# A change to a kernel

A Trainium2 kernel in Tile. Each change is traced through the code before it is run; then its result is given, and at the end why.

## The inputs

From the reference program:

~~~python
D_MODEL = 1024
BATCH = 1
SEQ = 256
DEPTH = 2
HEAD_DIM = 64
ROPE_THETA = 500000.0
ROT_DIM = HEAD_DIM // 4
BLOCK = 128
EPS = 1e-6
NEG = -1e30
DILATED_PATTERNS = ((128, 1), (512, 4), (2048, 16))
A_HEADS_PER_GROUP = 4
A_HEADS = A_HEADS_PER_GROUP * len(DILATED_PATTERNS)
A_WIDTH = A_HEADS * HEAD_DIM
A_OUT = A_HEADS_PER_GROUP * HEAD_DIM
B_HEADS = 4
B_QK_WIDTH = B_HEADS * 2 * HEAD_DIM
B_V_DIM = 2 * HEAD_DIM
B_V_WIDTH = B_HEADS * B_V_DIM
POOL_WINDOWS = (2, 4, 8, 16)
C_GROUPS = len(POOL_WINDOWS)
C_GROUP_DIM = 128
C_WIDTH = C_GROUPS * C_GROUP_DIM
N_BRANCH = 3
OFF_QA = 0
OFF_KA = OFF_QA + A_WIDTH
OFF_VA = OFF_KA + A_WIDTH
OFF_QB = OFF_VA + A_WIDTH
OFF_KB = OFF_QB + B_QK_WIDTH
OFF_VB = OFF_KB + B_QK_WIDTH
OFF_C = OFF_VB + B_V_WIDTH
OFF_G = OFF_C + C_WIDTH
IN_COLS = OFF_G + N_BRANCH * D_MODEL
D_FF = 3584
N_EXPERTS = 8
TOP_K = 2
N_DENSE = (DEPTH + 1) // 2
N_MOE = DEPTH // 2
kernel_name = "hybrid_dilated_diff_pool_moe_block"
~~~

The reference program's inputs, by name, type and shape:

~~~text
x: float32 [1, 256, 1024]
positions: int32 [1, 256]
norm1_g: float32 [2, 1024]
w_in: float32 [2, 1024, 7424]
b_gate: float32 [2, 3, 1024]
diff_lambda: float32 [2, 4, 64]
diff_subln_g: float32 [2, 128]
pool_w: float32 [2, 4, 128, 128]
pool_scale: float32 [2, 512]
w_proj_a: float32 [2, 256, 1024]
w_proj_b: float32 [2, 512, 1024]
w_proj_c: float32 [2, 512, 1024]
w_out: float32 [2, 1024, 1024]
norm2_g: float32 [2, 1024]
ffn_w_gate: float32 [1, 1024, 3584]
ffn_w_up: float32 [1, 1024, 3584]
ffn_w_down: float32 [1, 3584, 1024]
moe_router: float32 [1, 1024, 8]
moe_w_gate: float32 [1, 8, 1024, 3584]
moe_w_up: float32 [1, 8, 1024, 3584]
moe_w_down: float32 [1, 8, 3584, 1024]
final_norm_g: float32 [1024]
~~~

## The kernel

This version passes the check below. Parts that the changes do not touch are left out, as marked.

~~~python
import math
from contextlib import ExitStack, nullcontext
import numpy as np
import concourse.bass as bass
import concourse.tile as tile
from concourse import mybir
from concourse._compat import with_exitstack
F32 = mybir.dt.float32
F32R = mybir.dt.float32r
BF16 = mybir.dt.bfloat16
I32 = mybir.dt.int32
AF = mybir.ActivationFunctionType
OP = mybir.AluOpType
AX = mybir.AxisListType
T, DM, DEPTH, HD = 256, 1024, 2, 64
NT, KD = T // 128, DM // 128
# ... lines 17 to 19 left out
DFF, NE = 3584, 8
NBF = DFF // 512
BLOCKS = ((0, 1024), (1024, 1024), (2048, 1024), (3072, 512))
# ... lines 23 to 25 left out
PI = math.pi
def _constants():
    parts, off = [], {}
    def put(name, a):
        off[name] = (sum(p.shape[1] for p in parts), a.shape[1])
        parts.append(np.ascontiguousarray(a, dtype=np.float32))
    i = np.arange(128)
    put("ident", np.eye(128))
    q = np.arange(T)[:, None]
    k = np.arange(T)[None, :]
    for g, (w, d) in enumerate(DIL):
        ok = (q >= k) & ((q - k) % d == 0) & ((q - k) // d <= w // d)
        m = np.where(ok, 0.0, NEG)
        put(f"mask{g}", np.concatenate([m[:128, :128], m[128:]], axis=1))
    m = np.where(q >= k, 0.0, NEG)
    put("mask3", np.concatenate([m[:128, :128], m[128:]], axis=1))
    s = np.arange(T)[:, None]
    t = np.arange(T)[None, :]
    for g, w in enumerate(POOL_WINDOWS):
# ... lines 45 to 51 stand in the diff
    put("low", np.tile((np.arange(NE)[None, :] < np.arange(NE)[:, None]).reshape(1, -1), (128, 1)))
    put("inv", np.tile(500000.0 ** (-np.arange(0, 16, 2) / 16.0), (128, 1)))
    return np.concatenate(parts, axis=1), off
def _two_pi_parts(n, bits):
    parts, rest = [], 2 * PI
    for _ in range(n):
        e = math.floor(math.log2(rest)) - bits + 1
        c = math.floor(rest / 2.0 ** e) * 2.0 ** e
        parts.append(c)
        rest -= c
    return parts + [rest]
# ... lines 63 to 70 left out
def trunk(ctx: ExitStack, tc: tile.TileContext, coff, cst, x, positions, norm1_g, w_in, b_gate, diff_lambda,
          diff_subln_g, pool_w, pool_scale, w_proj_a, w_proj_b, w_proj_c, w_out, norm2_g,
          ffn_w_gate, ffn_w_up, ffn_w_down, moe_router, moe_w_gate, moe_w_up, moe_w_down,
          final_norm_g, out):
    nc = tc.nc
    ACT, DVE, TEN = mybir.EngineType.Activation, mybir.EngineType.DVE, mybir.EngineType.PE
    V, S, G, PE = nc.vector, nc.scalar, nc.gpsimd, nc.tensor
    WARM = (4, 7, 3, 8)
    RA, RB, WA, WB, LROPE, LC, TAB, LBT = 3, 3, 1, 2, 2, 2, 2, 1
    CAPS = {"tmp": 4, "P": 6, "PT": 3, "A": 2, "B": 2}
    AHEAD, AHEAD2 = 4, 3
    NRAW, NRAW2, NRAW3, NPAIR = 3, 5, 2, 3
    cp = ctx.enter_context(tc.tile_pool(name="const", bufs=1))
    wp = ctx.enter_context(tc.tile_pool(name="weights", bufs=1))
    sp = ctx.enter_context(tc.tile_pool(name="state", bufs=1))
    pp_cm = [tc.tile_pool(name="psum", bufs=4, space=bass.MemoryType.PSUM)]
# ... lines 87 to 94 left out
    plan, halves = [], []
    def by_tiles(src):
        return src.rearrange("(k p) c -> p k c", p=128)
    def by_rows(src):
        return src.rearrange("(p k) c -> p k c", p=128)
    def use_views(views, fn, wide=False, expert=None, source=None):
        plan.append(("w", [len(raws)], fn))
        raws.append(views)
        experts.append(expert)
        sources.append(source)
        n = sum(v.shape[1] * v.shape[2] for v in views)
        step = n if wide else 1024
        halves.extend((len(raws) - 1, o, step) for o in range(0, n, step))
        first.append(len(halves) - n // step)
    def use(src, fn):
        use_views([by_tiles(src)], fn)
    def use_group(srcs, fn):
# ... lines 112 to 115 left out
        plan.append(("g", ids, fn))
    def do(fn, *a):
        plan.append(("f", fn, a))
    raws, first, experts, sources = [], [], [], []
    raw_t, conv_t = {}, {}
    st = {"dma": 0, "conv": 0, "hi": 0, "rate": 2, "half": 0}
    rings = []
    def pump(limit=1 << 30):
        while st["dma"] < min(len(raws), limit):
            u = st["dma"]
            ring = next((q for q in rings if q[3] < q[2]), None)
            if ring is None:
# ... lines 128 to 141 left out
        if ring[1] == "hTl":
            rings.remove(ring)
        ring[3] -= 1
        pump()
    def unless_few(engine, e):
        if e is None or "few" not in R:
# ... lines 148 to 156 stand in the diff
            u, o, n = halves[st["hi"]]
            if o == 0:
                st["wh"] = converted("wh")
            hi = st["wh"][:, o:o + n]
            with unless_few(ACT, experts[u]):
                S.activation(hi, raw_t[u][0][:, o:o + n], AF.Copy)
            conv_t[st["hi"]] = hi
            st["hi"] += 1
    def convert(upto):
        while st["conv"] < min(upto, len(halves)):
            j = st["conv"]
            u, o, n = halves[j]
# ... lines 169 to 171 left out
            if o == 0:
                st["wl"] = converted("wl")
            lo = st["wl"][:, o:o + n]
            raw = raw_t[u][0][:, o:o + n]
            with unless_few(DVE, experts[u]):
                V.tensor_tensor(lo, raw, hi.bitcast(F32), op=OP.subtract)
            conv_t[j] = [t.rearrange("p (k c) -> p k c", c=c) for t in (hi, lo, raw)[:2 if experts[u] is None else 3]]
            st["conv"] += 1
            if experts[u] is None and (j + 1 == len(halves) or halves[j + 1][0] != u):
# ... lines 181 to 184 left out
    def add_bg(name, gen, prio=5):
        it = [name, gen, prio, 0, None, {}, {}]
        bg.append(it)
        bg.sort(key=lambda t: t[2])
        advance(it)
# ... lines 190 to 196 left out
    def allowed(it, rush=False):
        if it[4] is not None and not it[4]() or not rush and it[3] > st["half"]:
            return False
        return all(n + sum(o[5].get(k, 0) for o in bg if o is not it) <= CAPS[k] for k, n in it[6].items())
# ... lines 201 to 208 left out
        return any(it[0].startswith(pre) for it in bg)
    def finish_bg(name=""):
        while pending(name):
            it = next((it for it in bg if it[0].startswith(name) and allowed(it, True)), None)
            if it is None:
                it = next(it for it in bg if allowed(it, True))
# ... lines 215 to 221 stand in the diff
                op[1](*op[2])
                continue
            js = [j for u in op[1] for j in range(first[u], first[u + 1] if u + 1 < len(first) else len(halves))]
            if op[0] == "w":
                for h, j in enumerate(js):
                    convert(j + ahead(j))
                    op[2](h, *conv_t.pop(j))
                    if experts[halves[j][0]] is not None:
                        let_go(halves[j][0])
                    step_bg()
            else:
                def get(n):
                    convert(js[n] + 1)
                    return conv_t[js[n]]
                op[2](get, js[0])
# ... lines 237 to 239 left out
        for q in (plan, halves, raws, first, experts, sources):
            q.clear()
        st.update(dma=0, conv=0, hi=0)
    def mm3(ps, xh, xl, wh, wl, start, stop):
        PE.matmul(ps, xh, wl, start=start, stop=False)
        PE.matmul(ps, xh, wh, start=False, stop=False)
        PE.matmul(ps, xl, wh, start=False, stop=stop)
    def split(hi, lo, src, scale=None):
        split_hi(hi, src, scale)
        split_lo(hi, lo, src, scale)
    def split_hi(hi, src, scale):
        S.activation(hi, src, AF.Copy, scale=1.0 if scale is None else scale)
    def split_lo(hi, lo, src, scale):
        if scale is None:
            V.tensor_tensor(lo, src, hi.bitcast(F32), op=OP.subtract)
        else:
            V.scalar_tensor_tensor(lo, src, scale, hi.bitcast(F32), op0=OP.mult, op1=OP.subtract)
    def const(name, lo=0, hi=None):
        o, n = coff[name]
        return cst[:, o + lo:o + (n if hi is None else hi)]
    def load_const(name, pool=None):
        t = (pool or cp).tile([128, coff[name][1]], F32, tag=name, name=name)
        nc.sync.dma_start(t, const(name))
        return t
    xt = [sp.tile([128, DM], F32, tag=f"x{i}", name=f"x{i}") for i in range(NT)]
    def bcast(src, n, tag, bufs=1, pool=None):
        t = (pool or sp).tile([128, n], F32, tag=tag, name=tag, bufs=bufs)
        nc.sync.dma_start(t, bass.AP(tensor=src.tensor, offset=src.offset, ap=[[0, 128], [1, n]]))
        return t
    def gain(src):
        return bcast(src, DM, "gain")
    junk = cp.tile([128, 256], BF16, tag="junk", name="junk")
    V.memset(junk, 0.0)
    def warm(n):
        p = tmp()
        for _ in range(2 * n):
            PE.matmul(p[:, :256], junk[:, :128], junk, start=True, stop=True)
    def small(n, name, dt=F32, bufs=2):
        return sp.tile([128, n], dt, tag=name, name=name, bufs=bufs)
    def rsqrt(ssq, n, mean, mul=1.0, step=lambda: None):
        v = small(n, f"rv{n}")
        V.tensor_scalar(v, ssq[:, 0:n], -0.5 / mean, -0.5 * EPS, op0=OP.mult, op1=OP.add)
        step()
        r = small(n, f"rr{n}")
        V.tensor_scalar(r.bitcast(I32), v.bitcast(I32), -0.5, float(0x5f3759df - 2 ** 30 - 2 ** 22), op0=OP.mult, op1=OP.add)
        step()
        a = small(n, f"ra{n}")
        for it in range(3):
# ... lines 288 to 291 left out
            V.scalar_tensor_tensor(r, a, 1.5, r, op0=OP.add, op1=OP.mult)
# ... lines 293 to 296 left out
    def columns(src, name):
        t = small(KD, name, bufs=1)
        nc.sync.dma_start(t, src.rearrange("(k p) -> p k", p=128))
        return [t[:, k:k + 1] for k in range(KD)]
    def gained(i, n):
        if n == 0:
            st["y", i] = sp.tile([128, DM], F32, tag="nat", name="nat", bufs=2)
        c = slice(n * 512, (n + 1) * 512)
        V.tensor_tensor(st["y", i][:, c], xt[i][:, c], st["gb"][:, c], op=OP.mult)
    def add(i, n, ps):
        c = slice(n * 512, (n + 1) * 512)
        V.tensor_tensor(xt[i][:, c], xt[i][:, c], ps[n][i], op=OP.add)
    def squares(i, n):
# ... lines 310 to 312 left out
        S.activation(st["sq"], xt[i][:, n * 512:(n + 1) * 512], AF.Square,
                     accum_out=st["ssq"][:, n * 2 + i:n * 2 + i + 1])
    def inv_rms(step=lambda: None):
        q = st["ssq"]
        V.tensor_tensor(q[:, 0:2], q[:, 0:2], q[:, 2:4], op=OP.add)
# ... lines 318 to 321 left out
    def transposed(y, i, dst, k0, scale=None, bank=tmp):
        p = bank()
        for k in range(4):
            PE.transpose(p[:, k * 128:(k + 1) * 128], y[:, k * 128:(k + 1) * 128], ident)
        n = 1 if isinstance(scale, list) else min(4, dst.per)
        parts = []
        for k in range(0, 4, n):
            hi, lo = dst.dest(k0 + k, n, i)
            parts.append((hi, lo, p[:, k * 128:(k + n) * 128].rearrange("p (k t) -> p k t", k=n),
                          scale[k0 + k] if n == 1 else scale))
        for hi, lo, src, sc in parts:
            split_hi(hi, src, sc)
        for hi, lo, src, sc in parts:
            split_lo(hi, lo, src, sc)
    def new_hT():
        return Cols([[sp.tile([128, KD, T], F32R, tag=t, name=t) for t in ("hTh", "hTl")]], KD)
    def pieces(pool, tag, bufs, n):
        return Cols([[pool.tile([128, 2, T], F32R, tag=tag, name="cols", bufs=bufs) for _ in range(2)]
                     for _ in range(n // 2)], 2)
    def begin_T(i, bank=tmp, halves=(0, 1), raw=False, scale=None):
        if i == 0:
            st["hT"] = st["new"]()
        for h in halves:
            transposed((xt[i] if raw else st["y", i])[:, h * 512:(h + 1) * 512], i, st["hT"], h * 4, scale, bank)
    def last_group(ps, mm, route=False):
        def fn(get, j):
# ... lines 348 to 381 left out
    def first_group(ps, bank, start=False, func=None):
# ... lines 383 to 421 left out
        for hi, lo in hs:
# ... lines 423 to 477 left out
    def mixer(l):
        L = {}
        lam_init = 0.8 - 0.6 * math.exp(-0.3 * l)
        def mt(shape, tag, bufs=1, dt=F32):
# ... lines 482 to 582 left out
        def mask_max(p, mask, m0, m1):
            P = mt([128, 384], "P", 6)
# ... lines 585 to 600 left out
        def attn_a(h):
# ... lines 602 to 612 left out
            P = [mask_max(ps[g], masks[g], m[:, g:g + 1], m[:, 3 + g:4 + g]) for g in range(3)]
# ... lines 614 to 647 left out
            for i in range(NT):
                dst = L["oa"][:, i, h * 64:(h + 1) * 64]
                for g in range(3):
                    src = o[:, i * 192 + g * 64:i * 192 + (g + 1) * 64]
# ... lines 652 to 697 left out
        def attn_b(h):
# ... lines 699 to 707 left out
            P = [mask_max(ps[c], masks[3], m[:, 2 * c:2 * c + 1], m[:, 2 * c + 1:2 * c + 2]) for c in range(2)]
# ... lines 709 to 794 left out
                        V.scalar_tensor_tensor(t, t, 1.0, state["ps"][i], op0=OP.add, op1=OP.mult)
# ... lines 796 to 803 left out
        for b in range(3):
            z_block(b * 512, 512, ev_qk("qa", b))
            if b == 0:
                do(loads)
                do(lambda: add_bg("lam", lam(), 1))
# ... lines 809 to 814 left out
        def start_a():
            for h in range(4):
                add_bg(f"A{h}", attn_a(h), 3)
            add_bg("Atail", attn_a_tail(), 3)
            st["rate"] = RA
        def start_b():
            for h in range(4):
                add_bg(f"B{h}", attn_b(h), 4)
            add_bg("Btail", attn_b_tail(), 4)
# ... lines 824 to 829 left out
        do(lambda: add_bg("C", pool_c(), 2))
# ... lines 831 to 833 left out
        for j, (n, g) in enumerate(order):
            if j == 3:
                do(finish_bg, "C")
# ... lines 837 to 839 left out
        do(finish_bg, "A")
# ... lines 841 to 843 left out
        do(finish_bg)
# ... lines 845 to 863 left out
        do(lambda: Wp.__setitem__(slice(0, 2), [W[0], W[1]]))
        if l == 0:
            do(lambda: st.update(new=lambda: pieces(mp, "qk", 10, KD)))
# ... lines 867 to 869 left out
    def ffn(wg, wu, wd):
        F = {}
        def gate_up(key, w, b, mid=None):
            state = {"k": 0}
            def fn(h, hi, lo):
                if state["k"] == 0:
                    bank = acc if key == "g" and b == 1 else tmp
                    F[key] = [bank(), bank()]
                k0 = state["k"]
                for i in range(NT):
                    group_mm(F[key][i], st["hT"], [(hi, lo)], k0, i, k0 == 0, k0 + 2 == KD)
                state["k"] += 2
            for kk in range(2):
                use(w[kk * 512:(kk + 1) * 512, b * 512:(b + 1) * 512], fn)
                if kk == 0 and mid is not None:
                    do(*mid)
        def act(b):
            F["a"] = []
            for i in range(NT):
                s = mp.tile([128, 512], F32, tag="gate", name="gate", bufs=12)
                S.activation(s, F["g"][i], AF.Silu, scale=of(st["r"], i))
                a = mp.tile([128, 512], F32, tag="gate", name="gate", bufs=12)
                V.scalar_tensor_tensor(a, F["u"][i], of(st["r"], i), s, op0=OP.mult, op1=OP.mult)
                F["a"].append(a)
        def aT(b):
            F["aT", b] = pieces(mp, "gate", 12, 4)
            for i in range(NT):
                transposed(F["a"][i], i, F["aT", b], 0)
        def down(b, mid=None):
            for n in range(2):
                if n and mid is not None:
                    do(*mid)
                def fn(h, hi, lo, n=n):
                    if b == 0 and h == 0:
                        F["y", n] = [acc(), acc()]
                    for i in range(NT):
                        group_mm(F["y", n][i], F["aT", b], [(hi, lo)], h * 2, i, b == 0 and h == 0, False)
                use(wd[b * 512:(b + 1) * 512, n * 512:(n + 1) * 512], fn)
# ... lines 908 to 912 left out
        use_group([wg[kk * 512:(kk + 1) * 512, 0:512] for kk in range(2)], first_group(gs, acc, func=AF.Silu))
        for b in range(NBF):
            if b == 1:
                do(lambda: st.update(gb=gain(norm1_g[1])))
            if b:
                gate_up("g", wg, b, (aT, b - 1))
            gate_up("u", wu, b)
            do(act, b)
            if b:
                down(b - 1, (aT, b) if b == NBF - 1 else None)
        b = NBF - 1
        Y = [None, None]
        do(lambda: Y.__setitem__(slice(0, 2), [F["y", 0], F["y", 1]]))
        do(lambda: st.update(new=new_hT))
        def mm(i, n, hs):
            group_mm(Y[n][i], F["aT", b], hs[2 * n:2 * n + 2], 0, i, False, True)
        use_group([wd[b * 512:(b + 1) * 512, n * 512:(n + 1) * 512] for n in range(2)], last_group(Y, mm))
    def router_loads():
# ... lines 931 to 937 stand in the diff
        w = R["wr"].rearrange("p (k e) -> p k e", e=NE)
        for k in range(KD):
            V.tensor_scalar(w[:, k], w[:, k], R["g"][k], None, op0=OP.mult)
        split(R["r"][:, :, 0], R["r"][:, :, 1], w)
        tri = cp.tile([128, 128], BF16, tag="trib", name="trib")
        V.tensor_copy(tri, R["tri"])
        R["tri"] = tri
        R["one"] = cp.tile([128, 128], BF16, tag="oneb", name="oneb")
        V.memset(R["one"], 1.0)
    def open_ring():
        mpa_cm.__exit__(None, None, None)
        E["cm1"] = tc.tile_pool(name="ring", bufs=1, side="right")
        rings.append([E["cm1"].__enter__(), "raw2", NRAW2, 0])
        pump()
    def open_moe():
# ... lines 953 to 955 left out
        hT = Cols([[E["p"].tile([128, KD, T], F32R, tag="raw3", name="h2T", bufs=NRAW3) for _ in range(2)]], KD)
        st["new"] = lambda: hT
        E["ring"] = [E["p"], "raw3", NRAW3, 2]
        rings.append(E["ring"])
        pump()
    def route(j0):
        low, trib, oneb = R["low"], R["tri"], R["one"]
        selb = ep.tile([128, NT, NE], BF16, tag="selb", name="selb")
        gate = ep.tile([128, NT, NE], F32, tag="gates", name="gates")
        posm = ep.tile([128, NT, NE], F32, tag="posm", name="posm")
        sel, lg, rank = (ep.tile([128, NT, NE], F32, tag=n, name=n) for n in ("sel", "lg", "rank"))
        lgp = tmp()
        def logits(i):
            for k in range(KD):
                for j, x in enumerate(st["hT"].at(k, i)):
                    PE.matmul(lgp[:, i * 16:i * 16 + 16], x, R["r"][:, k].rearrange("p a e -> p (a e)"),
                              start=k == 0 and j == 0, stop=k == KD - 1 and j == 1)
        def top2():
# ... lines 974 to 976 left out
            V.tensor_tensor(lg, lg, p[:, :, 1], op=OP.add)
            yield
            rows = lg[:, :, None, :].to_broadcast([128, NT, NE, NE])
            cols = lg[:, :, :, None].to_broadcast([128, NT, NE, NE])
            gt = ep.tile([128, NT, NE, NE], F32, tag="P0", name="gt")
            ge = ep.tile([128, NT, NE, NE], F32, tag="P1", name="ge")
            V.tensor_tensor(ge, rows, cols, op=OP.is_equal)
            V.tensor_tensor(gt, rows, cols, op=OP.is_gt)
            for i in range(NT):
                V.tensor_tensor(ge[:, i], ge[:, i], low.rearrange("p (a b) -> p a b", a=NE), op=OP.mult)
            yield
            V.tensor_tensor(gt, gt, ge, op=OP.add)
            yield
            V.tensor_reduce(rank, gt, axis=AX.X, op=OP.add)
# ... lines 991 to 995 left out
        begin_T(1, halves=(1,), raw=True)
# ... lines 997 to 1007 left out
        PE.matmul(pos_p[:, 0:NE], trib, selb[:, 0], start=True, stop=True)
        PE.matmul(pos_p[:, NE:2 * NE], oneb, selb[:, 0], start=True, stop=False)
        PE.matmul(pos_p[:, NE:2 * NE], trib, selb[:, 1], start=False, stop=True)
        PE.matmul(cnt_p[:, 0:NE], oneb, selb[:, 0], start=True, stop=False)
        PE.matmul(cnt_p[:, 0:NE], oneb, selb[:, 1], start=False, stop=True)
        warm(WARM[2])
        convert_hi(j0 + NPAIR - 1)
        V.scalar_tensor_tensor(posm.rearrange("p i e -> p (i e)"), pos_p[:, :NT * NE], 1.0,
                               sel.rearrange("p i e -> p (i e)"), op0=OP.add, op1=OP.mult)
        R["h"] = [st["y", i] for i in range(NT)]
        R["gate"], R["posm"], R["lg"], R["sel"], R["r"] = gate, posm, lg, sel, st["r"]
        R["nS"] = ep.tile([128, NE], F32, tag="nS", name="nS")
        R["cnts"] = ep.tile([128, NE], F32, tag="cnts", name="cnts")
        V.tensor_scalar(R["nS"], cnt_p[:, 0:NE], 64.5, -1.0, op0=OP.is_lt, op1=OP.mult)
        V.tensor_copy(R["cnts"], cnt_p[:, 0:NE])
    def scale_h():
        for i in range(NT):
            for n in range(2):
# ... lines 1026 to 1032 stand in the diff
        R["cnt"] = small(1, "cnti", I32, bufs=1)
        V.tensor_copy(R["cnt"], mx)
    def order():
        few = small(NE, "ofew", bufs=1)
        V.tensor_scalar(few, R["nS"], -1.0, None, op0=OP.mult)
        t = ep.tile([128, NE, NE], F32, tag="PT", name="ord")
        key, p = small(NE, "okey", bufs=1), small(NE, "oplace", bufs=1)
        def rows(v):
# ... lines 1041 to 1043 left out
        V.tensor_tensor(t, rows(few), cols(few), op=OP.is_equal)
        V.tensor_tensor(t, t, R["low"].rearrange("p (a b) -> p a b", a=NE), op=OP.mult)
        V.tensor_reduce(key, t, axis=AX.X, op=OP.add)
        V.tensor_scalar(p, few, few[:, 0:1], 0.5, op0=OP.not_equal, op1=OP.mult)
        V.tensor_tensor(key, key, p, op=OP.add)
        V.tensor_tensor(t, rows(key), cols(key), op=OP.is_lt)
        V.tensor_reduce(p, t, axis=AX.X, op=OP.add)
        per = R["per"] = ep.tile([128, NE, NE], F32, tag="per", name="per")
        V.tensor_tensor(per, rows(p), cols(R["num"]), op=OP.is_equal)
        def placed(name, v):
            d = small(NE, name, bufs=1)
            V.tensor_tensor(t, per, rows(v), op=OP.mult)
            V.tensor_reduce(d, t, axis=AX.X, op=OP.add)
            return d
        few = placed("fews", few)
        V.memset(few[:, NE - 1:NE], 0.0)
        w = small(NE, "sw", bufs=1)
        V.tensor_tensor(w, few, R["pow"], op=OP.mult)
        m = small(1, "sm", bufs=1)
        V.tensor_reduce(m, w, axis=AX.X, op=OP.add)
        R["mask"] = small(1, "si", I32, bufs=1)
        V.tensor_copy(R["mask"], m)
        R["fews"] = few
        R["nums"] = small(NE, "ids", I32, bufs=1)
        V.tensor_copy(R["nums"], placed("idf", R["num"]))
    def by_place():
        posm = ep.tile([128, NT, NE], F32, tag="poss", name="poss")
        t = ep.tile([128, NE, NE], F32, tag="PT", name="ord")
        for i in range(NT):
            V.tensor_tensor(t, R["per"], R["posm"][:, i, None, :].to_broadcast([128, NE, NE]), op=OP.mult)
            V.tensor_reduce(posm[:, i], t, axis=AX.X, op=OP.add)
        R["posm"] = posm
        R["posu"] = ep.tile([128, NT, NE], F32, tag="posu", name="posu")
# ... lines 1077 to 1084 stand in the diff
        R["idx"] = nc.values_load_multi_w_load_instructions(R["nums"][0:1, :], engines=(mybir.EngineType.SP,), min_val=0,
                                                            max_val=NE - 1)[1]
    def gates():
        lg, sel, gate, r = R["lg"], R["sel"], R["gate"], R["r"]
        m = small(NT, "gm")
        V.tensor_reduce(m, lg, axis=AX.X, op=OP.max)
        V.scalar_tensor_tensor(m, m, -1.0, r[:, 0:NT], op0=OP.mult, op1=OP.mult)
        yield
        ex = small(NT * NE, "gex").rearrange("p (i e) -> p i e", i=NT)
        for i in range(NT):
            S.activation(ex[:, i], lg[:, i], AF.Exp, bias=of(m, i), scale=of(r, i))
        table(AF.Silu)
        yield
        V.tensor_tensor(ex, ex, sel, op=OP.mult)
        d = small(NT, "gd")
        V.tensor_reduce(d, ex, axis=AX.X, op=OP.add)
        V.reciprocal(d, d)
        V.tensor_tensor(ex, ex, d[:, :, None].to_broadcast([128, NT, NE]), op=OP.mult)
        t = ep.tile([128, NE, NE], F32, tag="PT", name="ord")
        for i in range(NT):
            V.tensor_tensor(t, R["per"], ex[:, i, None, :].to_broadcast([128, NE, NE]), op=OP.mult)
            V.tensor_reduce(gate[:, i], t, axis=AX.X, op=OP.add)
    def open_psum():
        pp_cm[0].__exit__(None, None, None)
        pp_cm[0] = tc.tile_pool(name="psum2", bufs=2, space=bass.MemoryType.PSUM, reuse_waits="tile")
# ... lines 1110 to 1120 stand in the diff
        def one_hot(e, r=None):
            X = R.setdefault(e, {})
# ... lines 1123 to 1140 stand in the diff
                    middle()
                p = tmp()
                for k in range(4):
                    kk = q * 4 + k
                    for i in range(NT):
# ... lines 1146 to 1165 stand in the diff
            V.tensor_copy(X["sg"], p[:, T:T + 1])
# ... lines 1167 to 1176 stand in the diff
                    if not f:
                        for o in range(0, n, 512):
                            w = slice(o, o + 512)
                            mm3(ps[:, cols.start + o:cols.start + o + 512], x[0][:, k], x[1][:, k], hi[:, kk, w], lo[:, kk, w],
                                fst, lst)
                        continue
                    q, c = at(k) if at else (k, 0)
                    w = x[2][:, q, c:c + 64]
                    for o in range(0, n, 2 * g):
                        for j in range(2):
                            PE.matmul(ps[j * 64:j * 64 + 64, cols.start + o:cols.start + o + g], w,
                                      raw[:, kk, o + j * g:o + j * g + g], start=fst, stop=lst)
        def from_expert(view, w, e, fn):
            return (view(w[e]), fn, True, None if base or e == NE - 1 else e,
                    (lambda: view(w[R["idx"][e]])) if e or base else None)
        def gate_up(e, key, w, b, after):
            c0, n = BLOCKS[b]
            rows = 2048 * 128 // n
            nu = DM // rows
            for u in range(nu):
                def fn(h, hi, lo, raw=None, u=u):
                    if u == 0:
                        R[e][key] = gu()
                    products(e, R[e][key][:, 0:n], R[e]["xg"], u * rows // 128, hi, lo, raw, slice(0, n), u == 0, u == nu - 1, n // 2)
                use_views(*from_expert(lambda m, u=u: [by_tiles(m[u * rows:(u + 1) * rows, c0:c0 + n])], w, e, fn))
                for f in after.get(u, ()):
                    do(*f)
# ... lines 1204 to 1218 stand in the diff
            X["aT", b] = [t[:, 0], t[:, 1], x]
# ... lines 1220 to 1233 stand in the diff
            nu = n // 256
# ... lines 1235 to 1250 stand in the diff
                                                           for q in range(2)], wd, e, fn))
                else:
                    use_views(*from_expert(lambda m, u=u: [by_rows(m[c0 + u * 256:c0 + u * 256 + 256, :])], wd, e, fn))
                for f in after.get(u, ()):
                    do(*f)
        def scale(e, n):
# ... lines 1257 to 1263 stand in the diff
            t = slice(i * 128, (i + 1) * 128)
            for f in few(e):
                if not f:
                    each = [(slice(0, 128), n, slice(0, 512))]
                else:
                    each = [(slice(n * 64, n * 64 + 64), 0, slice(0, 512))]
                for r, m, c in each:
                    for j in range(2):
                        PE.matmul(p[:, c], X["PT"][r, t], X["ys"][r, j, m, 0:c.stop - c.start], start=j == 0, stop=j == 1)
            return p
        def add_rows(n, i, p):
            V.tensor_tensor(xt[i][:, n * 512:(n + 1) * 512], xt[i][:, n * 512:(n + 1) * 512], p, op=OP.add)
        def combine(e):
            for n in range(2):
                scale(e, n)
                yield
            for n in range(2):
                for i in range(NT):
                    yield
                    add_rows(n, i, scatter(e, n, i))
        def last(e):
            ps = [scatter(e, 0, i) for i in range(NT)]
            scale(e, 1)
            for i in range(NT):
# ... lines 1288 to 1296 stand in the diff
            do(lambda: convert(here + NPAIR - 1))
            do(order)
        do(gather, 0, flags if base == 0 else None)
        if base == 0:
            do(by_place)
            do(names)
            do(lambda: convert(here + NPAIR))
            do(lambda: add_bg("gates", gates()))
            do(lambda: add_bg("h2", scale_h(), 4))
            do(count)
# ... lines 1307 to 1330 stand in the diff
        down(*seq[-1], {0: [(scale, e, 0)]})
        do(last, e)
    mp_cm = tc.tile_pool(name="mix", bufs=1)
    mp = mp_cm.__enter__()
    mpa_cm = tc.tile_pool(name="attn", bufs=1, side="right")
    mpa = mpa_cm.__enter__()
    masks = []
    for g in range(4):
        masks.append(mpa.tile([128, 384], F32, tag=f"mask{g}", name=f"mask{g}"))
    R, E = {}, {}
# ... lines 1341 to 1343 left out
    ep = Late()
    def begin():
        table(AF.Copy)
        warm(WARM[0])
        st.update(new=new_hT)
        begin_T(0, raw=True, scale=g_cols)
# ... lines 1350 to 1355 left out
    do(route, len(halves))
    moe(0, moe_w_gate[0], moe_w_up[0], moe_w_down[0])
    rings.append([wp, "raw", NRAW, 0])
    nc.sync.dma_start(xt[0], x[0, 0:128])
    ident = load_const("ident")
# ... lines 1361 to 1363 left out
    inv = load_const("inv")
# ... lines 1365 to 1369 left out
    most = nc.values_load(R["cnt"][0:1, 0:1], min_val=0, max_val=T)
    with tc.If(most > 128):
# ... lines 1372 to 1376 left out
    ys = [sp.tile([128, DM], F32, tag="nat", name="nat", bufs=2) for _ in range(NT)]
    for n in range(2):
        c = slice(n * 512, (n + 1) * 512)
        G.tensor_tensor(ys[1][:, c], xt[1][:, c], st["gb"][:, c], op=OP.mult)
    for n in range(2):
        c = slice(n * 512, (n + 1) * 512)
        S.activation(ys[0][:, c], xt[0][:, c], AF.Square, accum_out=ssq[:, n * 2:n * 2 + 1])
        V.tensor_tensor_reduce(junk2, xt[1][:, c], xt[1][:, c], 1.0, 0.0, op0=OP.mult, op1=OP.add,
                               accum_out=ssq[:, n * 2 + 1:n * 2 + 2])
    V.tensor_tensor(ssq[:, 0:2], ssq[:, 0:2], ssq[:, 2:4], op=OP.add)
    r = rsqrt(ssq, NT, DM)
    for n in range(2):
        c = slice(n * 512, (n + 1) * 512)
        V.scalar_tensor_tensor(ys[0][:, c], xt[0][:, c], r[:, 0:1], st["gb"][:, c], op0=OP.mult, op1=OP.mult)
        S.activation(ys[1][:, c], ys[1][:, c], AF.Copy, scale=r[:, 1:2])
        for i in range(NT):
            nc.sync.dma_start(out[0, i * 128:(i + 1) * 128, c], ys[i][:, c])
# ... lines 1394 to 1396 left out
_INS = ["x", "positions", "norm1_g", "w_in", "b_gate", "diff_lambda", "diff_subln_g", "pool_w", "pool_scale",
        "w_proj_a", "w_proj_b", "w_proj_c", "w_out", "norm2_g", "ffn_w_gate", "ffn_w_up", "ffn_w_down",
        "moe_router", "moe_w_gate", "moe_w_up", "moe_w_down", "final_norm_g"]
def kernel(**inputs):
# ... lines 1401 to 1403 left out
    arrays, args = {}, []
    cst, coff = _constants()
    for name in _INS:
        a = np.ascontiguousarray(inputs[name])
        arrays[f"in_{name}"] = a
        args.append(nc.dram_tensor(f"in_{name}", a.shape, mybir.dt.from_np(a.dtype), kind="ExternalInput").ap())
    arrays["in_const"] = cst
    c = nc.dram_tensor("in_const", cst.shape, mybir.dt.from_np(cst.dtype), kind="ExternalInput").ap()
    args.append(nc.dram_tensor("out_x", (1, T, DM), F32, kind="ExternalOutput").ap())
    with tile.TileContext(nc) as tc:
        trunk(tc, coff, c, *args)
    r = run_bass_kernel_spmd(nc, [arrays], core_ids=[0])
    return r.results[0]["out_x"]
~~~

## The check

Each version is built for the chip and then run in the instruction-level simulator with its race detector on. The run must end, and the outputs must be finite and agree with the reference within bounds. A version can fail by a data race, a semaphore race, a deadlock, NaN or inf, wrong values, a read of memory that it has not written, or a refusal by the build. The simulator fills memory that was never written with NaN and refuses most reads of bytes that still belong to an earlier tile. Tile gives a tile its slot at its first write; tiles of one tag take their slots in the order in which the code first writes them, while other ready work may be reordered; a deadlock over slots is found when the kernel is built.

## Change 1, to the kernel above

~~~diff
--- before.py
+++ after.py
@@ -45,7 +45,7 @@
         cnt = np.minimum(t + 1, w).astype(np.float32)
         b = np.where((s <= t) & (s > t - w), np.float32(1) / cnt, np.float32(0)) - (s == t)
         put(f"band{g}", np.concatenate([b[:128], b[128:, 128:]], axis=1))
-    put("iota", np.tile(np.arange(1, 257), (128, 1)))
+    put("iota", np.tile(np.arange(1, 129), (128, 1)))
     put("tri", i[:, None] < i[None, :])
     put("num", np.tile(np.arange(NE), (128, 1)))
     put("pow", np.tile(2.0 ** np.arange(NE), (128, 1)))
@@ -148,9 +148,6 @@
             return nullcontext()
         return tc.If((R["few"][engine] & (1 << e)) == 0)
     def converted(tag):
-        st[tag, "n"] = st.get((tag, "n"), -1) + 1
-        if "few" in R and st[tag, "n"] % 4 == 3:
-            return ep.tile([128, 2048], F32R, tag=tag, name=tag, bufs=1)
         return wp.tile([128, 2048], F32R, tag=tag, name=tag, bufs=NPAIR)
     def convert_hi(upto):
         while st["hi"] < min(upto, len(halves)):
@@ -215,7 +212,7 @@
             advance(it)
             st["half"] += 1
     def ahead(j):
-        return AHEAD if halves[j][2] == 1024 else AHEAD2 if "few" not in R else AHEAD2 + 1
+        return AHEAD if halves[j][2] == 1024 else AHEAD2
     def run_plan():
         for op in plan:
             if op[0] == "f":
@@ -931,7 +928,8 @@
         R["wr"] = small(KD * NE, "wr", bufs=1)
         nc.sync.dma_start(R["wr"].rearrange("p (k e) -> p k e", e=NE), moe_router[0].rearrange("(k p) e -> p k e", p=128))
         R["g"] = columns(norm2_g[1], "gT")
-        for n in ("tri", "low", "iota", "pow", "num"):
+        R["tri"] = load_const("tri", mpa)
+        for n in ("low", "iota", "pow", "num"):
             R[n] = load_const(n)
     def router_consts():
         R["r"] = cp.tile([128, KD, 2, NE], F32R, tag="rr", name="rr")
@@ -1026,7 +1024,6 @@
                 y = R["h"][i][:, n * 512:(n + 1) * 512]
                 S.activation(y, y, AF.Copy, scale=of(R["r"], i))
                 yield
-        st["gb"] = gain(final_norm_g)
     def count():
         mx = small(1, "cmax", bufs=1)
         V.tensor_reduce(mx, R["cnts"], axis=AX.X, op=OP.max)
@@ -1077,8 +1074,6 @@
         for i in range(NT):
             V.scalar_tensor_tensor(R["posu"][:, i], R["fews"], 64.0, posm[:, i], op0=OP.mult, op1=OP.add)
     def flags():
-        for n in ("wh", "wl"):
-            st[n, "n"] = 2
         R["few"] = {n: nc.values_load_multi_w_load_instructions(R["mask"][0:1, :], engines=(n,), min_val=0, max_val=255)[1][0]
                     for n in (ACT, DVE, TEN)}
     def names():
@@ -1110,11 +1105,11 @@
         pp[0] = pp_cm[0].__enter__()
         CAPS["tmp"] = 2
     def moe(base, wg, wu, wd):
-        def few(e):
+        def few(e, engine=TEN):
             if base or e == NE - 1:
                 yield False
                 return
-            with tc.If((R["few"][TEN] & (1 << e)) == 0) as c:
+            with tc.If((R["few"][engine] & (1 << e)) == 0) as c:
                 yield False
             with c.Else():
                 yield True
@@ -1123,18 +1118,19 @@
             X["P"] = [ep.tile([128, 128], F32, tag=f"P{i}", name=f"P{i}") for i in range(NT)]
             for i in range(NT):
                 args = (None, OP.is_equal) if r is None else (of(r, i), OP.is_equal, OP.mult)
-                V.tensor_scalar(X["P"][i], R["iota"][:, base:base + 128], R["posm"][:, i, e:e + 1], *args)
+                V.tensor_scalar(X["P"][i], R["iota"], R["posm"][:, i, e:e + 1], *args)
         def one_hot2(e):
             X = R[e]
-            X["P"] = [ep.tile([128, 128], F32, tag=f"P{i}", name=f"P{i}") for i in range(NT)]
+            X["Q"] = [ep.tile([128, 128], F32, tag=f"Q{i}", name=f"Q{i}") for i in range(NT)]
             for i in range(NT):
                 for h, pos in enumerate((R["posm"], R["posm"] if base else R["posu"])):
-                    V.tensor_scalar(X["P"][i][:, h * 64:h * 64 + 64], R["iota"][:, base + h * 64:base + h * 64 + 64],
+                    V.tensor_scalar(X["Q"][i][:, h * 64:h * 64 + 64], R["iota"][:, h * 64:h * 64 + 64],
                                     pos[:, i, e:e + 1], None, OP.is_equal)
         def gather(e, middle=None):
             X = R[e]
-            xg = sp.tile([128, 2, KD, 128], F32R, tag="hTh", name="xg")
-            x = ep.tile([128, KD, 128], F32, tag="xf", name="xf", bufs=1)
+            pool, tag, tagx = (sp, "hTh", "gain") if e % 2 == 0 else (ep, "xg", "xf")
+            xg = pool.tile([128, 2, KD, 128], F32R, tag=tag, name="xg", bufs=1)
+            x = None if base or e == NE - 1 else pool.tile([128, KD, 128], F32, tag=tagx, name="xf", bufs=1)
             X["xg"] = [xg[:, 0], xg[:, 1], x]
             for q in range(2):
                 if q and middle:
@@ -1146,20 +1142,26 @@
                         PE.matmul(p[:, k * 128:(k + 1) * 128], R["h"][i][:, kk * 128:(kk + 1) * 128], X["P"][i],
                                   start=i == 0, stop=i == NT - 1)
                 c = slice(q * 4, q * 4 + 4)
-                parts(e, *(t[:, c] for t in X["xg"]), p.rearrange("p (k s) -> p k s", k=4))
+                parts(e, *(t if t is None else t[:, c] for t in X["xg"]), p.rearrange("p (k s) -> p k s", k=4))
         def parts(e, hi, lo, x, src):
-            split_hi(hi, src, None)
-            if not base and e < NE - 1:
+            if "few" not in R:
+                split_hi(hi, src, None)
                 S.activation(x, src, AF.Copy)
-            split_lo(hi, lo, src, None)
+                split_lo(hi, lo, src, None)
+                return
+            for f in few(e, ACT):
+                S.activation(x if f else hi, src, AF.Copy)
+            for f in few(e, DVE):
+                if not f:
+                    split_lo(hi, lo, src, None)
         def slots2(e):
             yield ready(1, lambda: not pending("gates"), tmp=1)
             X = R[e]
             p = tmp()
             for i in range(NT):
-                PE.transpose(p[:, i * 128:(i + 1) * 128], X["P"][i], ident)
+                PE.transpose(p[:, i * 128:(i + 1) * 128], X["Q"][i], ident)
             for i in range(NT):
-                PE.matmul(p[:, T:T + 1], X["P"][i], R["gate"][:, i, e:e + 1], start=i == 0, stop=i == NT - 1)
+                PE.matmul(p[:, T:T + 1], X["Q"][i], R["gate"][:, i, e:e + 1], start=i == 0, stop=i == NT - 1)
             X["PT"] = ep.tile([128, T], F32R, tag="PT", name="PT")
             S.activation(X["PT"], p[:, :T], AF.Copy)
             X["sg"] = small(1, "slotg")
@@ -1167,10 +1169,6 @@
         def products(e, ps, x, k0, hi, lo, raw, cols, start, stop, g, at=None):
             nk, n = hi.shape[1], cols.stop - cols.start
             for f in few(e):
-                if f and start:
-                    for o in range(0, n, 256):
-                        if o % (2 * g) >= g:
-                            PE.matmul(ps[:, o:o + 256], junk[:, :128], junk, start=True, stop=True)
                 for kk in range(nk):
                     k = k0 + kk
                     fst, lst = start and kk == 0, stop and kk == nk - 1
@@ -1204,15 +1202,19 @@
         def silu(e, b):
             X, n = R[e], BLOCKS[b][1]
             X["s"] = ep.tile([128, 1024], F32, tag="s", name="s", bufs=1)
-            S.activation(X["s"][:, :n], X["g"][:, :n], AF.Silu)
+            for f in few(e, ACT):
+                c = slice(0, n // 2 if f else n)
+                S.activation(X["s"][:, c], X["g"][:, c], AF.Silu)
         def times_up(e, b):
             X, n = R[e], BLOCKS[b][1]
-            V.tensor_tensor(X["s"][:, :n], X["s"][:, :n], X["u"][:, :n], op=OP.mult)
+            for f in few(e, DVE):
+                c = slice(0, n // 2 if f else n)
+                V.tensor_tensor(X["s"][:, c], X["s"][:, c], X["u"][:, c], op=OP.mult)
         def aT(e, b):
             X, n = R[e], BLOCKS[b][1]
             if (e, b) == seq[-1]:
                 t = sp.tile([128, 2, 8, 128], F32R, tag="hTh", name="aT")
-                x = ep.tile([128, KD, 128], F32, tag="xf", name="af", bufs=1)
+                x = None
             else:
                 t = ep.tile([128, 2, 8, 128], F32R, tag="aT", name="aT", bufs=1)
                 x = ep.tile([128, 4, 128], F32, tag="af", name="af", bufs=1)
@@ -1220,14 +1222,19 @@
             rows = X["s"].rearrange("p (u q k) -> p u k q", k=2, q=128)
             for q in range(0, n // 128, 4):
                 p = tmp()
-                for k in range(4):
-                    PE.transpose(p[:, k * 128:(k + 1) * 128], rows[:, (q + k) // 2, (q + k) % 2], ident)
+                m = 0 if q else n // 256
+                for f in few(e):
+                    for k in range(m if f else 4):
+                        PE.transpose(p[:, k * 128:(k + 1) * 128], rows[:, (q + k) // 2, (q + k) % 2], ident)
                 src = p.rearrange("p (k s) -> p k s", k=4)
-                split_hi(t[:, 0, q:q + 4], src, None)
-                if not q and not base and e < NE - 1:
-                    m = n // 256
-                    S.activation(x[:, 0:m], src[:, 0:m], AF.Copy)
-                split_lo(t[:, 0, q:q + 4], t[:, 1, q:q + 4], src, None)
+                for f in few(e, ACT):
+                    if not f:
+                        split_hi(t[:, 0, q:q + 4], src, None)
+                    elif m:
+                        S.activation(x[:, 0:m], src[:, 0:m], AF.Copy)
+                for f in few(e, DVE):
+                    if not f:
+                        split_lo(t[:, 0, q:q + 4], t[:, 1, q:q + 4], src, None)
         def down(e, b, after):
             c0, n = BLOCKS[b]
             last = (e, b) == (NE - 1, len(BLOCKS) - 1)
@@ -1235,16 +1242,16 @@
             for u in range(nu):
                 def fn(h, hi, lo, raw=None, u=u):
                     X = R[e]
-                    if b == 0 and u == 0:
+                    if b % 2 == 0 and u == 0:
                         X["y"] = pp[0].tile([128, 1024], F32, tag="y", name="y", bufs=1)
-                    end = b == len(BLOCKS) - 1
+                    end = b % 2 == 1
                     m = n // 256
                     def at(k):
                         return k % m, k // m * 64
                     if last:
                         products(e, X["y"], X["aT", b], 0, hi, lo, raw, slice(u * 512, u * 512 + 512), False, True, 512, at)
                     else:
-                        products(e, X["y"], X["aT", b], u * 2, hi, lo, raw, slice(0, 1024), b == 0 and u == 0,
+                        products(e, X["y"], X["aT", b], u * 2, hi, lo, raw, slice(0, 1024), b % 2 == 0 and u == 0,
                                  end and u == nu - 1, 512, at)
                 if last:
                     use_views(*from_expert(lambda m, u=u: [by_rows(m[c0 + q * 256:c0 + q * 256 + 256, u * 512:u * 512 + 512])
@@ -1257,7 +1264,25 @@
             X = R[e]
             if n == 0:
                 X["ys"] = sp.tile([128, 2, 2, 512], F32R, tag="hTl", name="ys")
-            split(X["ys"][:, 0, n], X["ys"][:, 1, n], X["y"][:, n * 512:n * 512 + 512], X["sg"])
+            y = X["part"][:, n * 512:n * 512 + 512]
+            for f in few(e, DVE) if n else (False,):
+                if not f:
+                    V.tensor_tensor(y, y, X["y"][:, n * 512:n * 512 + 512], op=OP.add)
+            for f in few(e, ACT) if n else (False,):
+                if not f:
+                    split_hi(X["ys"][:, 0, n], y, X["sg"])
+            for f in few(e, DVE) if n else (False,):
+                if not f:
+                    split_lo(X["ys"][:, 0, n], X["ys"][:, 1, n], y, X["sg"])
+        def part(e):
+            X = R[e]
+            X["part"] = ep.tile([128, 1024], F32, tag="part", name="part", bufs=2)
+            for n in range(2):
+                yield
+                c = slice(n * 512, n * 512 + 512)
+                for f in few(e, ACT) if n else (False,):
+                    if not f:
+                        S.activation(X["part"][:, c], X["y"][:, c], AF.Copy)
         def scatter(e, n, i):
             X = R[e]
             p = tmp()
@@ -1288,9 +1313,10 @@
                 add_rows(0, i, ps[i])
             for i in range(NT):
                 add_rows(1, i, scatter(e, 1, i))
-        nb = len(BLOCKS)
-        seq = [(e, b) for e in range(NE) for b in range(nb)]
+        seq = [(2 * p + q, 2 * h + b) for p in range(NE // 2) for h in range(2) for q in range(2) for b in range(2)]
         here = len(halves)
+        if base:
+            do(lambda: V.tensor_scalar(R["posm"], R["posm"], float(-base), None, op0=OP.add))
         do(lambda: one_hot(0, R["r"] if base == 0 else None))
         if base == 0:
             do(open_psum)
@@ -1307,24 +1333,40 @@
         for j, (e, b) in enumerate(seq):
             n = BLOCKS[b][1]
             nu = n // 256
-            gate_up(e, "g", wg, b, {1: [(aT, *seq[j - 1])]} if j else {})
+            e0, b0 = seq[j - 1] if j else (None, None)
+            new = seq[j + 1][0] if j + 1 < len(seq) and seq[j + 1][1] == 0 else None
+            gate_up(e, "g", wg, b, {1: [(aT, e0, b0)]} if j else {})
             gate_up(e, "u", wu, b, {0: [(silu, e, b)]})
-            if b == 1:
+            if b == 2:
                 do(one_hot2, e)
-            if b == 2:
-                do(lambda e=e: add_bg("slots", slots2(e)))
-            more = e + 1 < NE
-            if b == nb - 1 and more:
-                do(one_hot, e + 1)
+            slots = (lambda e=e: add_bg("slots", slots2(e)),)
+            if (e % 2, b) == (0, 3):
+                do(*slots)
+            if j == len(seq) - 4 and base == 0:
+                do(lambda: st.update(gb=gain(final_norm_g)))
+            if new is not None:
+                if j == 1:
+                    do(finish_bg)
+                do(one_hot, new)
             if j:
                 after = {0: [(times_up, e, b)], 1: []}
-                if b == nb - 1:
-                    after[1].append((gather, e + 1) if more else (aT, e, b))
-                down(*seq[j - 1], after)
-                if b == 0:
-                    do(lambda e=e: add_bg(f"S{e}", combine(e - 1)))
-                if b == 1:
+                if new is not None:
+                    after[1].append((gather, new))
+                if j == len(seq) - 1:
+                    after[0] += [(finish_bg,), slots]
+                    after[1].append((aT, e, b))
+                if b0 in (0, 2):
+                    do(finish_bg, "part")
+                down(e0, b0, after)
+                if b0 == 1:
+                    do(lambda e0=e0: add_bg("part", part(e0), 3))
+                if b0 == 3:
+                    do(finish_bg, "slots")
+                    do(lambda e0=e0: add_bg(f"S{e0}", combine(e0)))
+                elif j > 1 and seq[j - 2][1] == 3:
                     do(finish_bg)
+                if (e % 2, b) == (1, 3) and j < len(seq) - 1:
+                    do(*slots)
             else:
                 do(times_up, e, b)
         e = NE - 1
~~~

### Trace

1. Hunks in order.
- `iota` shrinks to 128 columns (1..128).
- `converted` loses the `ep` slot; `wh`/`wl` come from `wp`, bufs `NPAIR` = 3.
- `ahead` for wide halves becomes `AHEAD2` = 3.
- `tri` loads into `mpa`.
- `gain(final_norm_g)` leaves `scale_h`.
- `flags` drops the counters.
- `few` takes an engine.
- `one_hot` reads all of `iota`; `one_hot2` writes new tags `Q0`, `Q1`.
- `gather`: even e uses `sp` tags `hTh` and `gain`, odd e uses `ep` tags `xg` and `xf`; `parts` branches per engine.
- `slots2` reads `X["Q"]`.
- `products` loses the junk matmuls.
- `silu`, `times_up`, `aT` handle half the columns in the few arm.
- `down`: a new PSUM tile `y` at b = 0 and b = 2.
- `scale` adds `X["y"]` into `X["part"]`; new `part`, tag `part`, bufs 2.
- `seq` interleaves expert pairs; `posm` is shifted by `-base`; the schedule is rewritten.

2. Weight slots. `convert(j + ahead(j))` converts indices below j + 3. That leaves j, j+1, j+2 live, three slots for bufs 3. The earlier count, j + 4, matched three `wp` slots plus one `ep` slot.

3. `tri` and `iota`. `router_consts` copies `R["tri"]` into `trib` in `cp`; its call relative to `open_ring`, which closes `mpa`, is left out. With base = 128, `posm - 128` compared to 1..128 selects the same slots as the old slice `iota[:, 128:256]`, and unselected entries become -128, matching nothing.

4. Removed junk matmuls. They filled `ps` columns the few arm leaves unwritten. With n = 1024 and g = 512, the few arm writes columns 0:512 on partitions 0:64 and 64:128. Readers in that arm: `silu` and `times_up` take `slice(0, n // 2)`. `aT` with q = 0 has m = 4 and transposes `rows[:, 0..1, 0..1]`, columns below 512; q = 4 has m = 0 and does nothing. For n = 512, g = 256, m = 2: `rows[:, 0, 0..1]` covers columns 0:256, exactly what was written. `part` and `scale` skip n = 1 when few. No printed reader touches the unwritten half.

5. New `parts`. ACT writes `hi` in the many arm and `x` in the few arm; `products` reads `x[0]`, `x[1]` or `x[2]` under the same mask bit on TEN. For e = 7 or base, `few` yields False only and `x` = None is never used. The branch `"few" not in R` serves the first half of `gather(0)`, where `x` exists. Tiles such as `xg`, `xf`, `aT` and `af` are now first written inside one arm only; the Trainium skill does not say how the builder treats that, so it stays a build risk.

6. The sequence: j0 (0,0), j1 (0,1), j2 (1,0), j3 (1,1), j4 (0,2), j5 (0,3), j6 (1,2), j7 (1,3), j8 (2,0) … j28 (6,2), j29 (6,3), j30 (7,2), j31 (7,3). `down(e0, b0)` runs one trip late. The tile `y`, bufs 1, is created at j1 (e0, b0), j3 (e1, b0), j5 (e0, b2), j7 (e1, b2).
- `part(0)` starts at j2 and is finished at j3 by `finish_bg("part")` before `down(1,0)`. `part(1)` starts at j4 and is finished at j5.
- `combine(0)` starts after `down(0,3)` at j6. At j7, `finish_bg("part")` does not cover "S0", and `down(1,2)` creates a new `y`. Can `scale(0, 1)` be traced after that first write? `add_bg` calls `advance` at once, tracing `scale(0, 0)`; `scale(0, 1)` follows at a later `step_bg`, and `gate_up` at j7 makes eight (n = 512 gives rows = 512, nu = 2, so four). Both scales therefore likely precede the new `y`; `advance` is left out.

7. Tags `gain` and `hTh`. `xf` of e0 takes tag `gain` (4096 B, as before) while `st["gb"]` from the norm holds it; its readers `gained` come earlier. `xf(2)` is written at j7 after the last reader `gate_up(0, ·, 3)` at j5. `gain(final_norm_g)` comes at j28, in the base = 0 pass, but `xf(6)` is still read in the few arm of `gate_up(6, ·, 3)` at j29. The new gb is a DMA on `nc.sync`, which waits for the slot, and weight loads for j29 are issued from a queue left out. If they sit behind it on SP, a cycle forms: gb waits on j29 matmuls, which wait on weights. A deadlock is possible, not shown. `aT(7,3)` takes `hTh` at j31, after `xg(6)`'s last read at j29.

8. The rewritten `scale`. The loops read `for f in few(e, ACT) if n else (False,)`. The three bodies are: add `X["y"]` into `part`, `split_hi`, `split_lo`, each running for n = 0 always and for n = 1 in the many arm. `X["part"]` was written by `part(e)`: n = 0 always, n = 1 in the many arm. VectorE's add has one PSUM input, which is legal. In the few arm partitions 0:64 hold output columns 0:512 and 64:128 hold 512:1024, matching `scatter`.

9. Start flag of the last block. `products(..., False, True, 512, at)` for (7,3) continues the `y` opened by `down(7,2)` at j31 with `b % 2 == 0 and u == 0`. `mm3` sets start per 512 columns, one bank each. The Trainium skill, PSUM — Partial Sum Buffer, states that the first-matmul flag clears written-bits per bank and quadrant; the few arm's two halves lie in different quadrants. Accumulation is intact.

10. Slots order. `one_hot2(0)` at j4 and `one_hot2(1)` at j6 share `Q0`/`Q1`; `slots2(0)` starts at j5 and is finished after `down(0,3)` at j6, later than `one_hot2(1)`. Is it traced before? It needs `tmp=1` and "gates" done (finished at j1); eight `step_bg` calls at j6's `gate_up` precede `one_hot2`, with the bufs of `ep` left out. `slots2(1)` at the end of j7 writes tag `PT` after `finish_bg` completes `combine(0)`, since `seq[5][1] == 3`. At j31, `(finish_bg,)` precedes `slots`, so `combine(6)` is done; whether `slots2(7)` has run before `do(scale, 7, 0)` rests on `advance` and `step_bg` during j31's `down`, which has three more units.

11. Space. New `ep` tags: `xg` 8192 B, `part` 8192 B, `Q` 1024 B or more; removed: `wh` and `wl` 16384 B, and `iota` plus `tri` 1024 B from `cp`. Growth is near zero; the total cannot be formed.

12. Weighing. No fault is certain on every schedule. The possible ones, in order: a build deadlock over the `gain` slot (step 7), builder handling of arm-only first writes (step 5), space. The riskiest new access is the few arm's read of the half-written `ps`, closed by `c = slice(0, n // 2 if f else n)` and `range(m if f else 4)`. The version is expected to pass, with modest confidence.

Verdict before the run: it passes the check (chance of passing: 52 in 100).

### Result

The version passed the check. It also gave the right result on a Trainium2 chip.

## Why change 1 passed

A near version read memory that it had not written, or went out of bounds:

~~~text
RuntimeError: Attempt to read data for psum tensor gu_6691 (id: 298) accessed memory that's potentially conflicting with
  - tmp_6419 (line 92, id: 291)
  - tmp_6490 (line 92, id: 294)
~~~

From that version to this one (the hunks that bear on the fault; one other is left out):

~~~diff
--- before.py
+++ after.py
@@ -1106,9 +1106,9 @@
         CAPS["tmp"] = 2
     def moe(base, wg, wu, wd):
-        def few(e):
+        def few(e, engine=TEN):
             if base or e == NE - 1:
                 yield False
                 return
-            with tc.If((R["few"][TEN] & (1 << e)) == 0) as c:
+            with tc.If((R["few"][engine] & (1 << e)) == 0) as c:
                 yield False
             with c.Else():
@@ -1197,8 +1203,12 @@
             X, n = R[e], BLOCKS[b][1]
             X["s"] = ep.tile([128, 1024], F32, tag="s", name="s", bufs=1)
-            S.activation(X["s"][:, :n], X["g"][:, :n], AF.Silu)
+            for f in few(e, ACT):
+                c = slice(0, n // 2 if f else n)
+                S.activation(X["s"][:, c], X["g"][:, c], AF.Silu)
         def times_up(e, b):
             X, n = R[e], BLOCKS[b][1]
-            V.tensor_tensor(X["s"][:, :n], X["s"][:, :n], X["u"][:, :n], op=OP.mult)
+            for f in few(e, DVE):
+                c = slice(0, n // 2 if f else n)
+                V.tensor_tensor(X["s"][:, c], X["s"][:, c], X["u"][:, c], op=OP.mult)
         def aT(e, b):
             X, n = R[e], BLOCKS[b][1]
@@ -1213,13 +1223,17 @@
             for q in range(0, n // 128, 4):
                 p = tmp()
-                for f in few(e) if q else (False,):
-                    for k in () if f else range(4):
+                m = 0 if q else n // 256
+                for f in few(e):
+                    for k in range(m if f else 4):
                         PE.transpose(p[:, k * 128:(k + 1) * 128], rows[:, (q + k) // 2, (q + k) % 2], ident)
                 src = p.rearrange("p (k s) -> p k s", k=4)
-                split_hi(t[:, 0, q:q + 4], src, None)
-                if not q and not base and e < NE - 1:
-                    m = n // 256
-                    S.activation(x[:, 0:m], src[:, 0:m], AF.Copy)
-                split_lo(t[:, 0, q:q + 4], t[:, 1, q:q + 4], src, None)
+                for f in few(e, ACT):
+                    if not f:
+                        split_hi(t[:, 0, q:q + 4], src, None)
+                    elif m:
+                        S.activation(x[:, 0:m], src[:, 0:m], AF.Copy)
+                for f in few(e, DVE):
+                    if not f:
+                        split_lo(t[:, 0, q:q + 4], t[:, 1, q:q + 4], src, None)
         def down(e, b, after):
             c0, n = BLOCKS[b]
@@ -1252,6 +1266,13 @@
                 X["ys"] = sp.tile([128, 2, 2, 512], F32R, tag="hTl", name="ys")
             y = X["part"][:, n * 512:n * 512 + 512]
-            V.tensor_tensor(y, y, X["y"][:, n * 512:n * 512 + 512], op=OP.add)
-            split(X["ys"][:, 0, n], X["ys"][:, 1, n], y, X["sg"])
+            for f in few(e, DVE) if n else (False,):
+                if not f:
+                    V.tensor_tensor(y, y, X["y"][:, n * 512:n * 512 + 512], op=OP.add)
+            for f in few(e, ACT) if n else (False,):
+                if not f:
+                    split_hi(X["ys"][:, 0, n], y, X["sg"])
+            for f in few(e, DVE) if n else (False,):
+                if not f:
+                    split_lo(X["ys"][:, 0, n], X["ys"][:, 1, n], y, X["sg"])
         def part(e):
             X = R[e]
@@ -1260,5 +1281,7 @@
                 yield
                 c = slice(n * 512, n * 512 + 512)
-                S.activation(X["part"][:, c], X["y"][:, c], AF.Copy)
+                for f in few(e, ACT) if n else (False,):
+                    if not f:
+                        S.activation(X["part"][:, c], X["y"][:, c], AF.Copy)
         def scatter(e, n, i):
             X = R[e]
~~~

The weak point was the removal of the junk matmuls from `products`. In the kernel before change 1, the loop under `if f and start:` wrote `ps[:, o:o + 256]` wherever `o % (2 * g) >= g`. Those are the columns the few arm never fills: 512:1024 for n = 1024, and 256:512 for n = 512 with g = 256. That fill is what let `silu` and `times_up` read `[:, :n]` safely.

The near version still read `X["g"][:, :n]` and `X["u"][:, :n]`, and by its diff had no fill. Its message names a read of `gu_6691` that touches bytes still belonging to `tmp_6419` and `tmp_6490`. The message does not name the instruction. It is likely `silu`'s activation, which comes before `times_up`.

The rule comes from the check and the message: most reads of bytes that still belong to an earlier tile are refused, and columns that the new tile never wrote can be such bytes. Here `c = slice(0, n // 2 if f else n)`, under `few(e, ACT)` and `few(e, DVE)`, limits both reads to the written half. `range(m if f else 4)` keeps `aT` inside the written part of `X["s"]`. For n = 1, `if not f` under `few` keeps `part` and `scale` off columns 512:1024 of `y` in the few arm; `if n else (False,)` only leaves n = 0 unconditional. Whether the near version's stale columns would reach the output on a chip: not run.

The trace in hindsight. Step 4 decided it, and step 12 named the closing lines. Step 6 is false in "`gate_up` at j7 makes eight": j7 is (1,3), n = 512, nu = 2 per projection, so four `step_bg` calls, as its own parenthesis says. Step 8 is false in "The loops read `for f in few(e, ACT) if n else (False,)`": only the `split_hi` loop does, and the other two read `few(e, DVE)`; its conclusion stands. Step 10 is false in resting the order of `slots2(7)` and `scale(7, 0)` on `advance` and `step_bg`: at j31 `seq[j - 2][1] == 3` holds, so the `do(finish_bg)` after `down(7, 2)` completes `slots2(7)` before `down(7, 3)` reaches `scale`. Steps 3, 6, 7, 10 and 11 rested on left-out lines (the call of `router_consts`, `advance`, the weight-load queue, the bufs of `ep`), and step 5 left the builder's behaviour open. The result settles these for this version: the build accepted arm-only first writes and the space, no deadlock arose over the `gain` slot, and the orderings of `y`, `Q0`/`Q1` and `PT` gave right values.

To carry over. When a change removes filler writes into a PSUM tile that one arm of a `tc.If` fills only partly, list every later reader on each engine. Check that its column range in that arm shrinks to what the arm wrote, and follow the narrowed range through the tiles derived from it.
